# A change to a kernel

A Trainium2 kernel in Tile for eight cores. Each change is traced through the code before it is run; then its result is given, and at the end why.

## The inputs

From the reference program:

~~~python
D_MODEL = 1024
BATCH = 1
SEQ = 1024
DEPTH = 2
N_A = DEPTH // 2
N_B = DEPTH - N_A
HEAD_DIM = 64
N_HEADS = D_MODEL // HEAD_DIM
N_META = 16
BLOCK = 128
PAD = BLOCK - N_META
D_DECAY_LORA = max(32, int(round(1.8 * D_MODEL ** 0.5 / 32)) * 32)
D_AAA_LORA = max(32, int(round(1.8 * D_MODEL ** 0.5 / 32)) * 32)
D_MV_LORA = max(32, int(round(1.3 * D_MODEL ** 0.5 / 32)) * 32)
D_GATE_LORA = max(32, int(round(0.6 * D_MODEL ** 0.8 / 32)) * 32)
D_FF = int(math.ceil(8 * D_MODEL / 3 / 256)) * 256
CONV_WIDTH = 3
GN_EPS = 64e-5
RMS_EPS = 1e-6
kernel_name = "yoco_rwkv7_stickbreaking_hybrid"
~~~

The reference program's inputs, by name, type and shape, before any split over the cores:

~~~text
x: bfloat16 [1, 1024, 1024]
meta_tokens: bfloat16 [16, 1024]
norm_mix_g: bfloat16 [2, 1024]
norm_ffn_g: bfloat16 [2, 1024]
ffn_up: bfloat16 [2, 1024, 5632]
ffn_conv_w: bfloat16 [2, 3, 5632]
ffn_conv_b: bfloat16 [2, 5632]
ffn_down: bfloat16 [2, 2816, 1024]
rw_mix: bfloat16 [1, 6, 1024]
rw_wr: bfloat16 [1, 1024, 1024]
rw_wk: bfloat16 [1, 1024, 1024]
rw_wv: bfloat16 [1, 1024, 1024]
rw_wo: bfloat16 [1, 1024, 1024]
rw_w0: bfloat16 [1, 1024]
rw_w1: bfloat16 [1, 1024, 64]
rw_w2: bfloat16 [1, 64, 1024]
rw_a0: bfloat16 [1, 1024]
rw_a1: bfloat16 [1, 1024, 64]
rw_a2: bfloat16 [1, 64, 1024]
rw_g1: bfloat16 [1, 1024, 160]
rw_g2: bfloat16 [1, 160, 1024]
rw_kk: bfloat16 [1, 1024]
rw_ka: bfloat16 [1, 1024]
rw_rk: bfloat16 [1, 16, 64]
rw_lnx_g: bfloat16 [1, 1024]
rw_lnx_b: bfloat16 [1, 1024]
rw_v0: bfloat16 [0, 1024]
rw_v1: bfloat16 [0, 1024, 32]
rw_v2: bfloat16 [0, 32, 1024]
kv_norm_g: bfloat16 [1024]
sb_wk: bfloat16 [1024, 1024]
sb_wv: bfloat16 [1024, 1024]
sb_wq: bfloat16 [1, 1024, 1024]
sb_wo: bfloat16 [1, 1024, 1024]
final_norm_g: bfloat16 [1024]
~~~

## The kernel

This version passes the check below. Parts that the changes do not touch are left out, as marked.

~~~python
from contextlib import ExitStack
import numpy as np
import concourse.bass as bass
from concourse import mybir
from concourse.kernels.custom_comms.mesh import tile_mesh_alltoall_device, tile_mesh_allgather_device
AF = mybir.ActivationFunctionType
OP = mybir.AluOpType
BF = mybir.dt.bfloat16
HF = mybir.dt.float16
F32 = mybir.dt.float32
G8 = [list(range(8))]
L, D, NM, T, NC_ = 1040, 1024, 16, 130, 8
E0 = T + 4
E1 = T + 2
FF, F2 = 2816, 5632
C = 64
NCH = 17
LP = NCH * C
NPAIR = 9
LN2 = float(np.log(2.0))
GN_EPS, RMS_EPS = 64e-5, 1e-6
def input_shard_spec():
    ax = ("core_a", "core_b", "hbm")
    return {
        "rw_kk": (None, ax),
        "rw_ka": (None, ax),
        "rw_rk": (None, ax, None),
        "rw_lnx_g": (None, ax),
        "rw_lnx_b": (None, ax),
    }
# ... lines 31 to 33 left out
    same = (p // 64) == (c // 64)
# ... lines 35 to 38 left out
    bones = same.astype(np.float32)
# ... lines 40 to 50 left out
def kernel(tc, ins, outs):
    nc = tc.nc
    V, A, P, PE = nc.vector, nc.scalar, nc.gpsimd, nc.tensor
# ... lines 54 to 56 left out
    def evac(out, in_):
        flip[0] ^= 1
        if flip[0]:
            A.copy(out, in_)
        else:
            V.tensor_copy(out, in_)
# ... lines 63 to 65 left out
    wpool = tc.sbuf_pool(name="wpool", bufs=12)
    with cpool as cp, wpool as wp:
        def slab_rows(w2d, k0, n=4, gate=None, gate_fn=None):
            t = wp.tile([128, 4, 1024], BF, name="slab", tag="slab")
            if gate is not None:
                (gate_fn or P.tensor_copy)(t[0:1, 0, 0:1], gate)
            nc.sync.dma_start(out=t[:, 0:n, :], in_=w2d[k0 * 128:(k0 + n) * 128, :].rearrange("(k p) n -> p k n", p=128))
            return t
        def slab_cols(w2d, c0):
            t = wp.tile([128, 8, 512], BF, name="slabc", tag="slab")
            nc.sync.dma_start(out=t[:], in_=w2d[:, c0:c0 + 512].rearrange("(k p) n -> p k n", p=128))
            return t
        def two(w2d, gate=None, gate_fn=None):
            return [slab_rows(w2d, 0, gate=gate, gate_fn=gate_fn), slab_rows(w2d, 4)]
        def ksl(slabs, kt, m):
            return slabs[kt // 4][:, kt % 4, m * 128:(m + 1) * 128]
        cst = cp.tile([128, cnp.shape[1]], HF, name="cst")
        A.dma_start(out=cst[:, 0:128], in_=cdram[:, 0:128])
        A.preload_act_table_set("natural_log_exp_and_others")
        def cc(name):
            o, n = coff[name]
            return cst[:, o:o + n]
        ident = cc("ident")
        identb = cp.tile([128, 128], BF, name="identb")
        V.tensor_copy(identb[:], ident)
        ones = cp.tile([128, 128], BF, name="ones")
        V.memset(ones[:], 1.0)
        mb = cp.tile([128, E0], BF, name="mb")
        V.memset(mb[:], 1.0)
        V.memset(mb[:, 0:2], 0.0)
        epsr = cp.tile([128, 1], F32, name="epsr")
        V.memset(epsr[:], RMS_EPS)
        epsg = cp.tile([128, 1], F32, name="epsg")
        V.memset(epsg[:], GN_EPS)
        bkk = cp.tile([128, 1], F32, name="bkk")
        V.memset(bkk[:], 10.0 * LN2)
        H = cp.tile([128, 8, E0], F32, name="H")
        VT = cp.tile([128, 112], F32, name="VT")
        CV = [cp.tile([128, 4, 44], F32, name=f"CV{i}") for i in range(2)]
        YG = cp.tile([128, 4 + LP], HF, name="YG")
# ... lines 106 to 108 left out
        rcv = {}
        for nme in "kvrg":
            rcv[nme] = rp.tile([128, LP], HF, name=f"r_{nme}")
            P.memset(rcv[nme][:, L:LP], 0.0)
        rwa = rp.tile([128, 2, LP], HF, name="r_wa")
# ... lines 114 to 116 left out
        AR = p1.tile([128, 2, LP], BF, name="AR")
        ARc = AR[:].rearrange("p a (c s) -> p a c s", s=C)
        PP = p1.tile([128, NCH, C + 1], F32, name="PP")
        aF = p1.tile([128, NCH, C], HF, name="aF")
        bt = p1.tile([128, NCH, C], BF, name="bt")
        kt = p1.tile([128, NCH, C], BF, name="kt")
        bh = p1.tile([128, NCH, C], HF, name="bh")
        kh = p1.tile([128, NCH, C], HF, name="kh")
        bvb = p1.tile([128, LP], HF, name="bvb")
        SS = p1.tile([128, NCH + 1, C], HF, name="SS")
        SBD = p1.tile([128, NCH, 128], HF, name="SBD")
        GT = p1.tile([128, NCH, 128], HF, name="GT")
# ... lines 129 to 132 left out
        pieces = [(0, 512), (512, 512), (1024, 64)]
        ET = mybir.EngineType
        with tc.sbuf_pool(name="p0", bufs=1) as sp, tc.psum_pool(name="q0", bufs=8) as pp, tc.manual_schedule(engines={ET.PE, ET.Activation, ET.DVE, ET.SP}):
            def bank(dt=F32):
                return pp.tile([128, 512 if dt is F32 else 1024], dt, name="bk", tag="bk")
            xa = sp.tile([128, 1024], BF, name="xa")
            xm = sp.tile([22, 1024], BF, name="xm")
            offx = nc.s_assert_within(pid * T - 20 * s1, 0, 890, skip_runtime_bounds_check_because="core 0 starts at 0, core 7 at 890")
            xin = ins["x"][0]
            vA = sp.tile([64, 128], BF, name="vA")
            vB = sp.tile([37, 128], BF, name="vB")
# ... lines 144 to 148 left out
            w1t = sp.tile([128, 8, 64], BF, name="w1t")
            a1t = sp.tile([128, 8, 64], BF, name="a1t")
            g1t = sp.tile([128, 8, 160], BF, name="g1t")
            w2t = sp.tile([65, 1024], BF, name="w2t")
            a2t = sp.tile([65, 1024], BF, name="a2t")
            g2a = sp.tile([128, 1024], BF, name="g2a")
            g2b = sp.tile([32, 1024], BF, name="g2b")
# ... lines 156 to 166 left out
            def vec(nm, r0, n):
                nc.sync.dma_start(out=vB[r0:r0 + n, :], in_=ins[nm][:].flatten().rearrange("(r p) -> r p", p=128))
# ... lines 169 to 171 left out
            for nm, r0, n in (("norm_ffn_g", 0, 16), ("kv_norm_g", 16, 8), ("final_norm_g", 24, 8)):
                vec(nm, r0, n)
            wv.append(slab_rows(ins["rw_wv"][0], 4))
            nc.sync.dma_start(out=g2a[:], in_=ins["rw_g2"][0, 0:128, :])
            nc.sync.dma_start(out=g2b[:], in_=ins["rw_g2"][0, 128:160, :])
            cvr = sp.tile([88, 2, 2, 128], BF, name="cvr")
            for l in range(2):
                nc.sync.dma_start(out=cvr[:, l, 0, :], in_=ins["ffn_conv_w"][l, 0:2, :].flatten().rearrange("(r p) -> r p", p=128))
                nc.sync.dma_start(out=cvr[0:44, l, 1, :], in_=ins["ffn_conv_w"][l, 2, :].rearrange("(r p) -> r p", p=128))
                nc.sync.dma_start(out=cvr[44:88, l, 1, :], in_=ins["ffn_conv_b"][l, :].rearrange("(r p) -> r p", p=128))
            P.memset(kh[:], 1.0)
            P.memset(kh[:, :, 0:1], 0.0)
# ... lines 184 to 189 left out
            vt = sp.tile([128, 64], F32, name="vt")
            vtb = sp.tile([128, 64], BF, name="vtb")
# ... lines 192 to 194 left out
            sq = sp.tile([128, 1024], BF, name="sq")
            ss = sp.tile([128, 2], F32, name="ss")
            V.memset(ss[:], 1.0)
            A.activation(sq[:], xa[:], AF.Square, accum_out=ss[:, 0:1])
            nm_ = sp.tile([22, 1024], HF, name="nm_")
            V.scalar_tensor_tensor(nm_[:], xm[:], 1.0, xm[:], OP.mult, OP.mult, accum_out=ss[0:22, 1:2])
            rs = sp.tile([128, 2], F32, name="rs")
            A.activation(rs[:], ss[:], AF.Ln, scale=1.0 / D, bias=epsr[:])
            A.activation(rs[:], rs[:], AF.Exp, scale=-0.5)
            na = sp.tile([128, 1024], HF, name="na")
            V.tensor_scalar(na[:], xa[:], rs[:, 0:1], None, OP.mult)
            V.tensor_scalar(nm_[:], xm[:], rs[0:22, 1:2], None, OP.mult)
            def vb(i, n, k=8):
                return vtb[:, i:i + k].unsqueeze(2).to_broadcast([128, k, n])
            xpn = sp.tile([128, 8, 154], HF, name="xpn")
            V.memset(xpn[:, :, 0:4], 0.0)
            b2 = bank(HF)
            for k in range(8):
                PE.transpose(b2[:, k * 22:(k + 1) * 22], nm_[:, k * 128:(k + 1) * 128], ident[0:22, 0:22])
            for q in range(2):
                b = bank(HF)
                for k in range(4 * q, 4 * q + 4):
                    PE.transpose(b[:, (k % 4) * 128:(k % 4 + 1) * 128], na[:, k * 128:(k + 1) * 128], ident)
                if q == 0:
                    V.tensor_tensor(xpn[:, 0:4, 20:148], b[:, 0:512].rearrange("p (k t) -> p k t", k=4), vb(0, 128, 4), OP.mult)
                else:
                    for k in range(4, 8):
                        A.activation(xpn[:, k, 20:148], b[:, (k % 4) * 128:(k % 4 + 1) * 128], AF.Copy, scale=vt[:, k:k + 1])
            b2v = b2[:, 0:176].rearrange("p (k t) -> p k t", k=8)
            V.tensor_tensor(xpn[:, :, 148:154], b2v[:, :, 0:6], vb(0, 6), OP.mult)
            V.tensor_tensor(xpn[:, :, 4:20], b2v[:, :, 6:22], vb(0, 16), OP.mult)
            off = 20 * s1
            ng = sp.tile([128, 8, T], HF, name="ng")
            dx = sp.tile([128, 8, T], HF, name="dx")
            V.tensor_copy(ng[:], xpn[:, :, bass.ds(off + 4, T)])
            V.tensor_tensor(dx[:], xpn[:, :, bass.ds(off + 3, T)], ng[:], OP.subtract)
            def mix_tile():
                return sp.tile([128, 8, T], HF, name="mx", tag="mx", bufs=4)
            def mixed_v(i):
                m = mix_tile()
                for k in range(8):
                    V.scalar_tensor_tensor(m[:, k, :], dx[:, k, :], vt[:, 16 + 8 * i + k:17 + 8 * i + k], ng[:, k, :], OP.mult, OP.add)
                return m
            def mixed_a(i):
                m = mix_tile()
                for k in range(8):
                    A.activation(m[:, k, :], dx[:, k, :], AF.Copy, scale=vt[:, 16 + 8 * i + k:17 + 8 * i + k])
                V.tensor_tensor(m[:], m[:], ng[:], OP.add)
                return m
            def mixed_p(i):
                m = mix_tile()
                P.tensor_tensor(m[:], dx[:], vb(16 + 8 * i, T), OP.mult)
                P.tensor_tensor(m[:], m[:], ng[:], OP.add)
                return m
            sndt = [wp.tile([128, 4096], HF, name="slabh", tag="slab") for _ in range(2)]
            snd = {}
            swa = sndt[0][:, 0:16 * T].rearrange("p (a k t) -> p a k t", k=8, a=2)
            for i, nme in enumerate("krvg"):
                o = 16 * T if i == 0 else (i - 1) * 8 * T
                snd[nme] = sndt[1 if i else 0][:, o:o + 8 * T].rearrange("p (k t) -> p k t", k=8)
            def a2a(nme):
                tile_mesh_alltoall_device(tc, by8(rcv[nme]), snd[nme], replica_groups=G8)
            xg = mixed_p(5)
            xw = mixed_v(1)
            xaa = mixed_a(4)
            b = bank()
            for k in range(8):
                PE.matmul(b[0:64, 0:T], w1t[:, k, :], xw[:, k, :], start=(k == 0), stop=(k == 7))
            b2 = bank()
            for k in range(8):
                PE.matmul(b2[0:64, 0:T], a1t[:, k, :], xaa[:, k, :], start=(k == 0), stop=(k == 7))
            tw = sp.tile([65, T], HF, name="tw")
            ta = sp.tile([65, T], HF, name="ta")
            V.memset(tw[64:65, :], 1.0)
            V.memset(ta[64:65, :], 1.0)
            A.activation(tw[0:64, :], b[0:64, 0:T], AF.Tanh)
            A.copy(ta[0:64, :], b2[0:64, 0:T])
            xk = mixed_v(2)
            for ia, (nme, w2, tt, sc) in enumerate((("w", w2t, tw, -0.5 * float(np.exp(-0.5))), ("a", a2t, ta, -0.5))):
                tmp = sp.tile([128, 8, T], F32, name="tmp", bufs=2)
# ... lines 275 to 283 left out
            for k in range(8):
                PE.matmul(b[:, 0:T], g1t[:, k, 0:128], xg[:, k, :], start=(k == 0), stop=(k == 7))
            b2 = bank()
            for k in range(8):
                PE.matmul(b2[0:32, 0:T], g1t[:, k, 128:160], xg[:, k, :], start=(k == 0), stop=(k == 7))
            tg1 = sp.tile([128, T], HF, name="tg1")
            tg2 = sp.tile([32, T], HF, name="tg2")
            A.activation(tg1[:], b[:, 0:T], AF.Tanh, scale=0.5)
            A.activation(tg2[:], b2[0:32, 0:T], AF.Tanh, scale=0.5)
            A.preload_act_table_set("natural_log_exp_and_others")
            P.tensor_scalar(tg1[:], tg1[:], 0.5, 0.5, OP.mult, OP.add)
# ... lines 295 to 297 left out
            def proj(dst, slabs, src, g0=0, g1=3):
                for g in range(g0, g1):
                    m0, n = 3 * g, min(3, 8 - 3 * g)
                    b = bank()
                    for j in range(n):
                        for k in range(8):
                            PE.matmul(b[:, j * T:(j + 1) * T], ksl(slabs, k, m0 + j), src[:, k, :], start=(k == 0), stop=(k == 7))
                    evac(dst[:, m0:m0 + n, :], b[:, 0:n * T].rearrange("p (m t) -> p m t", m=n))
            proj(snd["k"], wk, xk)
            a2a("k")
            xpr = sp.tile([128, 8, 154], BF, name="xpr")
            P.memset(xpr[:, :, 0:4], 0.0)
            b = bank(BF)
            for k in range(8):
                PE.transpose(b[:, k * 128:(k + 1) * 128], xa[:, k * 128:(k + 1) * 128], identb[:])
            b2 = bank(BF)
            for k in range(8):
                PE.transpose(b2[:, k * 22:(k + 1) * 22], xm[:, k * 128:(k + 1) * 128], identb[0:22, 0:22])
            A.copy(xpr[:, :, 20:148], b[:].rearrange("p (k t) -> p k t", k=8))
            b2v = b2[:, 0:176].rearrange("p (k t) -> p k t", k=8)
            A.copy(xpr[:, :, 148:154], b2v[:, :, 0:6])
            A.copy(xpr[:, :, 4:20], b2v[:, :, 6:22])
            P.tensor_copy(H[:], xpr[:, :, bass.ds(off, E0)])
            b = bank(BF)
# ... lines 322 to 324 left out
            cum = wp.tile([128, 2048], F32, name="slabf", tag="slab")[:, 0:LP]
            Pinv = wp.tile([128, 2048], F32, name="slabf", tag="slab")[:, 0:LP].rearrange("p (c s) -> p c s", s=C)
            rn = wp.tile([128, 2048], F32, name="slabf", tag="slab")[:, 0:LP]
            hb = wp.tile([128, 4096], HF, name="slabh", tag="slab")
# ... lines 329 to 335 left out
            kam = sp.tile([128, 2], F32, name="kam")
# ... lines 337 to 342 left out
            k2 = sp.tile([128, NCH, C], HF, name="k2")
            V.memset(fl(k2)[:, L:LP], 0.0)
            V.tensor_tensor(by8(fl(k2)), by8(rcv["k"]), by8(fl(t1)), OP.mult)
            ksq = bt
            A.activation(fl(ksq), rcv["k"][:], AF.Square, scale=kkv)
            V.tensor_tensor(Ph, Pinv, PP[:, :, C:C + 1].to_broadcast([128, NCH, C]), OP.mult)
            proj(snd["v"], wv, xv, 0, 1)
            for o, n in pieces:
                b = bank()
                PE.matmul(b[:, 0:n], cc("bones"), fl(ksq)[:, o:o + n], start=True, stop=True)
                V.tensor_scalar(rn[:, o:o + n], b[:, 0:n], 1e-24, float(2.0 ** 20), OP.max, OP.mult)
            A.activation(rn, rn, AF.Ln)
# ... lines 355 to 358 left out
            a2a("v")
            V.scalar_tensor_tensor(kkn.rearrange("p c s -> p (c s)"), rcv["k"][:], kkv, rn, OP.mult, OP.mult)
            V.tensor_tensor(by8(nbf), by8(kknf), by8(rwa[:, 1, :]), OP.mult)
            V.tensor_tensor(aF[:], kkn, PP[:, :, 0:C], OP.mult)
            V.tensor_tensor(bt[:], nb, Pinv, OP.mult)
            A.copy(ARc[:, 0], aF[:])
            P.tensor_tensor(bh[:], nb, Ph, OP.mult)
            for g in range(3):
                m0, n = 3 * g, min(3, 8 - 3 * g)
                b = bank()
                for j in range(n):
                    PE.matmul(b[:, j * T:(j + 1) * T], g2a[:, (m0 + j) * 128:(m0 + j + 1) * 128], tg1[:], start=True, stop=False)
                    PE.matmul(b[:, j * T:(j + 1) * T], g2b[:, (m0 + j) * 128:(m0 + j + 1) * 128], tg2[:], start=False, stop=True)
                A.copy(snd["g"][:, m0:m0 + n, :], b[:, 0:n * T].rearrange("p (m t) -> p m t", m=n))
            a2a("g")
            V.tensor_tensor(ARc[:, 1], rv["r"], PP[:, :, 1:C + 1], OP.mult)
            for l in range(2):
                b = bank(BF)
                PE.transpose(b[:, 0:88], cvr[:, l, 0, :], identb[0:88, 0:88])
                PE.transpose(b[:, 88:176], cvr[:, l, 1, :], identb[0:88, 0:88])
                A.copy(CV[l][:], b[:, 0:176].rearrange("p (a m) -> p a m", a=4))
            P.tensor_tensor(ch(bvb), rv["r"], k2[:], OP.mult)
            brk = p1.tile([128, 128], HF, name="brk")
            V.tensor_scalar(brk[:], cc("bones"), rkv, None, OP.mult)
            mones = p1.tile([128, 128], HF, name="mones")
            V.tensor_scalar(mones[:], cc("bones"), 1.0 / 64, None, OP.mult)
            wo0 = two(ins["rw_wo"][0], rcv["g"][0:1, 0:1], A.copy)
        with ExitStack():
            np_ = [128] * 8 + [64]
            flat = lambda t: t[:].rearrange("p c s -> p (c s)")
            btf, ktf, bhf, khf, aFf = flat(bt), flat(kt), flat(bh), flat(kh), flat(aF)
            with tc.sbuf_pool(name="p1b", bufs=5) as st, tc.psum_pool(name="q1b", bufs=8) as pp:
                def b1(dt=F32):
                    return pp.tile([128, 512 if dt is F32 else 1024], dt, name="b1", tag="b1")
                def b2(i=None):
                    return [pp.tile([128, 512], F32, name="b2", tag="b1") for _ in range(2)]
                load = {"A": 0.0, "V": 0.0}
                def ev(out, in_, cols):
                    ca, cv = load["A"] + cols * 0.83 + 190, load["V"] + cols * 1.04 + 130
                    if ca <= cv:
                        load["A"] = ca
                        A.copy(out, in_)
                    else:
                        load["V"] = cv
                        V.tensor_copy(out, in_)
                def scan_chunk(c, TM, UW):
                    par = c % 2
                    rs_ = slice(64 * par, 64 * par + 64)
                    if c < NCH - 1:
                        b = b1()
                        for h in range(2):
                            hs = slice(64 * h, 64 * h + 64)
                            PE.matmul(b[hs, 0:64], TM[rs_, 2, hs], UW[rs_, h, 0:64], start=True, stop=False, skip_group_check=True)
                            PE.matmul(b[hs, 0:64], TM[rs_, 3, hs], TM[rs_, 0, hs], start=False, stop=False, skip_group_check=True)
                        PE.matmul(b[:, 0:64], GT[:, c, :], SS[:, c, :], start=False, stop=True, skip_group_check=True)
                        V.scalar_tensor_tensor(SS[:, c + 1, :], SS[:, c, :], PP[:, c, C:C + 1], b[:, 0:64], OP.mult, OP.add)
                        load["V"] += 200
                    P.tensor_copy(SBD[0:64, c, 0:64], SS[0:64, c, :])
                    P.tensor_copy(SBD[64:128, c, 64:128], SS[64:128, c, :])
                def finish(g, y):
                    o, n = pieces[g]
                    mu = b1()
                    PE.matmul(mu[:, 0:n], mones[:], y[:, 0:n], start=True, stop=True)
                    V.tensor_tensor(y[:, 0:n], y[:, 0:n], mu[:, 0:n], OP.subtract)
                    y2 = st.tile([128, 512], BF, name="y2", bufs=1)
                    A.activation(y2[:, 0:n], y[:, 0:n], AF.Square)
                    yield
                    bb = b1()
                    PE.matmul(bb[:, 0:n], brk[:], bvb[:, o:o + n], start=True, stop=True)
                    bo = st.tile([128, 512], HF, name="bo", bufs=1)
                    V.tensor_tensor(bo[:, 0:n], bb[:, 0:n], rcv["v"][:, o:o + n], OP.mult)
                    va = b1()
                    PE.matmul(va[:, 0:n], mones[:], y2[:, 0:n], start=True, stop=True)
                    rs2 = st.tile([128, 512], F32, name="rs2", bufs=1)
                    A.activation(rs2[:, 0:n], va[:, 0:n], AF.Ln, bias=epsg[:])
                    rs3 = st.tile([128, 512], HF, name="rs3", bufs=1)
                    A.activation(rs3[:, 0:n], rs2[:, 0:n], AF.Exp, scale=-0.5)
                    yield
                    V.scalar_tensor_tensor(y[:, 0:n], y[:, 0:n], lgv, rs3[:, 0:n], OP.mult, OP.mult)
                    V.scalar_tensor_tensor(y[:, 0:n], bo[:, 0:n], lbv, y[:, 0:n], OP.add, OP.add)
                    P.tensor_tensor(YG[:, 4 + o:4 + o + n], y[:, 0:n], rcv["g"][:, o:o + n], OP.mult)
                ys = [None] * 3
                def pair(p):
                    n = np_[p]
                    t0 = 128 * p
                    nch = n // 64
                    idn = ident[0:n, 0:n]
                    MK = st.tile([128, 2, 512], HF, name="MK", bufs=7)
                    MA = st.tile([128, 2, 128], HF, name="MA", bufs=4)
                    b = b2()
                    bA = b1()
                    for h in range(2):
                        hs = slice(64 * h, 64 * h + 64)
                        ar = AR[hs, :, t0:t0 + n]
                        bv = b[h][0:n, :].rearrange("p (a t) -> p a t", a=4)
                        PE.matmul(bv[:, 0:2, 0:n], btf[hs, t0:t0 + n], ar, start=True, stop=True)
                        PE.matmul(bv[:, 2:4, 0:n], ktf[hs, t0:t0 + n], ar, start=True, stop=True)
                    mk4 = MK[:].rearrange("p h (a t) -> p h a t", a=4)
                    mskv = cc("mask")[:, 0:512].rearrange("p (a t) -> p a t", a=4)
                    for h in range(2):
                        V.tensor_tensor(mk4[0:n, h, :, 0:n], b[h][0:n, :].rearrange("p (a t) -> p a t", a=4)[:, :, 0:n], mskv[0:n, :, 0:n], OP.mult)
                    bAs = [bA, b1()]
                    for h in range(2):
                        hs = slice(64 * h, 64 * h + 64)
                        PE.matmul(bAs[h][0:n, 0:n], AR[hs, 0, t0:t0 + n], btf[hs, t0:t0 + n], start=True, stop=True)
                        V.tensor_tensor(MA[0:n, h, 0:n], bAs[h][0:n, 0:n], cc("mask")[0:n, 512:512 + n], OP.mult)
                    load["V"] += 1800
                    mk = [[MK[0:n, h, o:o + n] for o in range(0, 512, 128)] + [MA[0:n, h, 0:n]] for h in range(2)]
                    yield
                    TM = st.tile([128, 4, 128], HF, name="TM", bufs=7)
                    b = b1(HF)
                    for i, src in enumerate((rcv["v"][:, t0:t0 + n], aFf[:, t0:t0 + n], bhf[:, t0:t0 + n], khf[:, t0:t0 + n])):
                        PE.transpose(b[0:n, i * 128:(i + 1) * 128], src, ident)
                    ev(TM[0:n], b[0:n, 0:512].rearrange("p (a c) -> p a c", a=4), 512)
                    full = n == 128
                    def npev(b, lo, hi):
                        t = st.tile([128, 2, 320], HF, name="NP", bufs=10)
                        if full:
                            for h in range(2):
                                ev(t[:, h, lo:hi], b[h][:, lo:hi], hi - lo)
                        else:
                            for h in range(2):
                                for o in range(lo, 256, 128):
                                    ev(t[0:n, h, o:o + n], b[h][0:n, o:o + n], n)
                                ev(t[0:n, h, 256:320], b[h][0:n, 256:320], 64)
                        return t
                    b = b2()
                    for h in range(2):
                        PE.matmul(b[h][0:n, 0:n], mk[h][0], mk[h][4], start=True, stop=True)
                        PE.matmul(b[h][0:n, 128:128 + n], mk[h][4], mk[h][0], start=True, stop=True)
                        PE.matmul(b[h][0:n, 256:320], idn, cc("i64")[0:n, :], start=True, stop=False)
                        for o in range(0, n, 64):
                            PE.matmul(b[h][0:n, 256:320], idn, mk[h][0][:, o:o + 64], start=False, stop=(o + 64 == n))
                    cur = npev(b, 0, 320)
                    yield
                    for it in range(1, 5):
                        b = b2()
                        last = it == 4
                        for h in range(2):
                            Pm, PT, TT = cur[0:n, h, 0:n], cur[0:n, h, 128:128 + n], cur[0:n, h, 256:320]
                            o = 128 if last else 0
                            PE.matmul(b[h][0:n, o:o + n], PT, Pm, start=True, stop=True)
                            if full and not last:
                                PE.matmul(b[h][:, 128:320], Pm, cur[:, h, 128:320], start=True, stop=False, skip_group_check=True)
                            else:
                                if not last:
                                    PE.matmul(b[h][0:n, 128:128 + n], Pm, PT, start=True, stop=True)
                                PE.matmul(b[h][0:n, 256:320], Pm, TT, start=True, stop=False, skip_group_check=True)
                            PE.matmul(b[h][0:n, 256:320], idn, TT, start=False, stop=True, skip_group_check=True)
                        cur = npev(b, 128 if last else 0, 320)
                        yield
                    b = b2()
                    TF = st.tile([128, 2, 128], HF, name="TF", bufs=4)
                    Xv = st.tile([128, 2, 64], HF, name="Xv", bufs=4)
                    UW = st.tile([128, 2, 128], HF, name="UW", bufs=7)
                    for h in range(2):
                        Pm, TT = cur[0:n, h, 128:128 + n], cur[0:n, h, 256:320]
                        PE.matmul(b[h][0:n, 0:64], Pm, TT, start=True, stop=False)
                        PE.matmul(b[h][0:n, 0:64], idn, TT, start=False, stop=True)
                        PE.matmul(b[h][0:n, 128:192], mk[h][2], TM[0:n, 0, 64 * h:64 * h + 64], start=True, stop=True)
                    for h in range(2):
                        V.tensor_tensor(TF[0:n, h, 0:n].rearrange("p (a t) -> p a t", t=64), b[h][0:n, 0:64].unsqueeze(1).to_broadcast([n, n // 64, 64]), cc("bones")[0:n, 0:n].rearrange("p (a t) -> p a t", t=64), OP.mult)
                    load["V"] += 500
                    for h in range(2):
                        ev(Xv[0:n, h, :], b[h][0:n, 128:192], 64)
                    yield
                    b = b1()
                    for h in range(2):
                        o = h * 128
                        PE.matmul(b[0:n, o:o + 64], TF[0:n, h, 0:n], Xv[0:n, h, :], start=True, stop=True)
                        PE.matmul(b[0:n, o + 64:o + 128], TF[0:n, h, 0:n], TM[0:n, 1, 64 * h:64 * h + 64], start=True, stop=True)
                    ev(UW[0:n, :, :], b[0:n, 0:256].rearrange("p (a t) -> p a t", a=2), 256)
                    yield
                    if 2 * p < NCH - 1:
                        b = b2()
                        for par in range(2):
                            rs_ = slice(64 * par, 64 * par + 64)
                            for h in range(2):
                                hs = slice(64 * h, 64 * h + 64)
                                PE.matmul(b[par][hs, 0:64], UW[rs_, h, 64:128], TM[rs_, 2, hs], start=True, stop=True)
                        for h in range(2):
                            hs = slice(64 * h, 64 * h + 64)
                            for par in range(2):
                                ev(GT[hs, 2 * p + par, hs], b[par][hs, 0:64], 64)
                    bq = b1()
                    for h in range(2):
                        hs = slice(64 * h, 64 * h + 64)
                        PE.matmul(bq[hs, 0:n], UW[0:n, h, 64:128], mk[h][1], start=True, stop=True)
                    Qt = st.tile([128, 128], HF, name="Qt", bufs=7)
                    V.tensor_tensor(Qt[:, 0:n], bq[:, 0:n], AR[:, 1, t0:t0 + n], OP.add)
                    load["V"] += 260
                    yield
                    for c in range(2 * p, 2 * p + nch):
                        scan_chunk(c, TM, UW)
                        yield
                    g = p // 4
                    if p % 4 == 0:
                        ys[g] = st.tile([128, 512], HF, name="ysb", bufs=3)
                    b = b1()
                    o = (p % 4) * 128
                    for h in range(2):
                        hs = slice(64 * h, 64 * h + 64)
                        PE.matmul(b[hs, 0:n], UW[0:n, h, 0:64], mk[h][1], start=True, stop=False, skip_group_check=True)
                        PE.matmul(b[hs, 0:n], TM[0:n, 0, hs], mk[h][3], start=False, stop=False, skip_group_check=True)
                    for j in range(nch):
                        PE.matmul(b[:, 64 * j:64 * j + 64], SBD[:, 2 * p + j, :], Qt[:, 64 * j:64 * j + 64], start=False, stop=(j == nch - 1), skip_group_check=True)
                    ev(ys[g][:, o:o + n], b[:, 0:n], n)
                    if p % 4 == 3 or p == NPAIR - 1:
                        yield
                        yield from finish(g, ys[g])
                live, nxt, tick = [], 0, 0
                while live or nxt < NPAIR:
                    if nxt < NPAIR and tick % 2 == 0:
                        live.append(pair(nxt))
                        nxt += 1
                    tick += 1
                    for gen in list(live):
                        try:
                            next(gen)
                        except StopIteration:
                            live.remove(gen)
        p1stack.close()
        rstack.close()
        def a2a_tokens(sp, src_ap, ne, name):
            snd = sp.tile([128, 8, ne], HF, name="snd" + name)
            V.tensor_copy(snd[:], src_ap)
            r = sp.tile([128, 8, ne], HF, name="rcv" + name)
            tile_mesh_alltoall_device(tc, r[:], snd[:], replica_groups=G8)
            return r
        def windows(buf, start, ne):
            a = buf[:, start:start + ne].unsqueeze(1).to_broadcast([128, 8, ne])
            return bass.AP(a.tensor, a.offset, [a.ap[0], [T, 8], [1, ne]])
        def add_proj(sp, bank, slabs, src, hv, ne):
            for g in range(3):
                m0, n = 3 * g, min(3, 8 - 3 * g)
                b = bank()
                for j in range(n):
                    for k in range(8):
                        PE.matmul(b[:, j * ne:(j + 1) * ne], ksl(slabs, k, m0 + j), src[:, k, :], start=(k == 0), stop=(k == 7))
                V.tensor_tensor(hv[:, m0:m0 + n, :], hv[:, m0:m0 + n, :], b[:, 0:n * ne].rearrange("p (m t) -> p m t", m=n), OP.add)
        def rstd(sp, bank, hv, ne):
            b = bank()
            sq = sp.tile([128, 8, E0], BF, name="sqn")
            for q in range(2):
                A.activation(sq[:, 4 * q:4 * q + 4, 0:ne], hv[:, 4 * q:4 * q + 4, :], AF.Square)
                for k in range(4 * q, 4 * q + 4):
                    PE.matmul(b[:, 0:ne], ones[:], sq[:, k, 0:ne], start=(k == 0), stop=(k == 7))
            r = sp.tile([128, E0], F32, name="rstd")
            A.activation(r[:, 0:ne], b[:, 0:ne], AF.Ln, scale=1.0 / D, bias=epsr[:])
            A.activation(r[:, 0:ne], r[:, 0:ne], AF.Exp, scale=-0.5)
            return r
        def normed(out, hv, r, gi, ne):
            for k in range(8):
                V.scalar_tensor_tensor(out[:, k, :], hv[:, k, :], VT[:, gi + k:gi + k + 1], r[:, 0:ne], OP.mult, OP.mult)
        def ffn(lay, hv, ne, mask):
            no = ne - 2
            up, dn = ins["ffn_up"][lay], ins["ffn_down"][lay]
            cb = {}
            for i in (0, 5, 6, 1, 7, 2, 8, 3, 9, 4, 10):
                cb[i] = slab_cols(up, 512 * i)
            dsl = [slab_rows(dn, 4 * i, min(4, 22 - 4 * i)) for i in range(6)]
            with tc.sbuf_pool(name="ff", bufs=1) as sp, tc.psum_pool(name="fq", bufs=5) as pp:
                def bank():
                    return pp.tile([128, 512], F32, name="bk", tag="bk")
# ... lines 623 to 625 left out
                hn = sp.tile([128, 8, ne], HF, name="hn")
                normed(hn, hv, r, 16 + 8 * lay, ne)
                act = sp.tile([128, 22, no], HF, name="act")
                acc = [pp.tile([128, 512], F32, name=f"acc{i}", bufs=1) for i in range(3)]
                w = CV[lay]
                def conv(m):
                    b = bank()
                    for k in range(8):
                        PE.matmul(b[:, 0:ne], cb[m // 4][:, k, (m % 4) * 128:(m % 4) * 128 + 128], hn[:, k, :], start=(k == 0), stop=(k == 7))
                    t = sp.tile([128, no], F32, name="cv", bufs=6)
                    A.activation(t[:], b[:, 2:ne], AF.Identity, scale=w[:, 2, m:m + 1], bias=w[:, 3, m:m + 1])
                    V.scalar_tensor_tensor(t[:], b[:, 1:ne - 1], w[:, 1, m:m + 1], t[:], OP.mult, OP.add)
                    V.scalar_tensor_tensor(t[:], b[:, 0:no], w[:, 0, m:m + 1], t[:], OP.mult, OP.add)
                    return t
                for i in range(22):
                    tg = conv(i)
                    tv = conv(22 + i)
                    sg = sp.tile([128, no], F32, name="sg", bufs=4)
                    A.activation(sg[:], tg[:], AF.Silu)
                    V.tensor_tensor(act[:, i, :], sg[:], tv[:], OP.mult)
                    for m in range(8):
                        PE.matmul(acc[m // 3][:, (m % 3) * no:(m % 3) * no + no], dsl[i // 4][:, i % 4, m * 128:(m + 1) * 128], act[:, i, :], start=(i == 0 and m % 3 == 0), stop=(i == 21), skip_group_check=True)
                ho = hv[:, :, 2:ne]
                for g in range(3):
# ... lines 650 to 652 left out
        with tc.sbuf_pool(name="w0", bufs=1) as sp, tc.psum_pool(name="w0q", bufs=4) as pp:
            bank = lambda: pp.tile([128, 512], F32, name="bk", tag="bk")
            yr = a2a_tokens(sp, windows(YG, 0, E0), E0, "y")
            add_proj(sp, bank, wo0, yr, H, E0)
        h2 = ffn(0, H, E0, None)
        wsb = {"k": two(ins["sb_wk"]), "v": two(ins["sb_wv"]), "q": two(ins["sb_wq"][0])}
        rstack = ExitStack()
        rp = rstack.enter_context(tc.sbuf_pool(name="rcv1", bufs=1))
        rcv = {n: rp.tile([128, L], HF, name=f"r1_{n}") for n in "kvq"}
        with tc.sbuf_pool(name="qk", bufs=1) as sp, tc.psum_pool(name="qkp", bufs=4) as pp:
            bank = lambda: pp.tile([128, 512], F32, name="bk", tag="bk")
            ho = h2[:, :, 2:E1]
            r = rstd(sp, bank, ho, T)
            xkv = sp.tile([128, 8, T], HF, name="xkv")
            xq = sp.tile([128, 8, T], HF, name="xq")
            normed(xkv, ho, r, 32, T)
            normed(xq, ho, r, 8, T)
            for nme, src in (("k", xkv), ("q", xq), ("v", xkv)):
                dst = sp.tile([128, 8, T], HF, name="s1" + nme)
                for g in range(3):
# ... lines 673 to 678 left out
                    if nme == "q":
                        A.mul(dst[:, m0:m0 + n, :], bv, 0.125)
                    else:
                        evac(dst[:, m0:m0 + n, :], bv)
                tile_mesh_alltoall_device(tc, rcv[nme][:].rearrange("p (r t) -> p r t", r=8), dst[:], replica_groups=G8)
        wo1 = two(ins["sb_wo"][0], rcv["v"][0:1, 0:1])
        groups = [(0, 384), (384, 384), (768, 272)]
        OG = rp.tile([128, 2 + L], HF, name="OG")
        V.memset(OG[:, 0:2], 0.0)
        with tc.sbuf_pool(name="at", bufs=1) as sp, tc.psum_pool(name="atq", bufs=3) as pp:
            vtok = sp.tile([128, 9, 128], HF, name="vtok")
            for g in range(2):
                ks = range(8 * g, min(9, 8 * g + 8))
                b = pp.tile([128, 1024], HF, name="O", bufs=2)
                for k in ks:
                    n = min(128, L - 128 * k)
                    PE.transpose(b[0:n, (k % 8) * 128:(k % 8) * 128 + 128], rcv["v"][:, 128 * k:128 * k + n], ident)
                n = 128 if g == 0 else 16
                V.tensor_copy(vtok[0:n, ks[0]:ks[-1] + 1, :], b[0:n, 0:128 * len(ks)].rearrange("p (k c) -> p k c", c=128))
            am2 = cc("am").unsqueeze(1).to_broadcast([128, 2, 128])
            units = {}
            for q0, qn in groups:
                for kb in range((q0 + qn - 1) // 128, -1, -1):
# ... lines 702 to 706 left out
                    z = pp.tile([128, 2, 512], F32, name="z2")
                    for h in range(2):
                        hs = slice(64 * h, 64 * h + 64)
                        PE.matmul(z[0:kn, h, 0:n], rcv["k"][hs, 128 * kb:128 * kb + kn], rcv["q"][hs, qs:qs + n], start=True, stop=True)
                    s32 = sp.tile([128, 2, 384], F32, name="s32", bufs=3)
                    A.activation(s32[0:kn, :, 0:n], z[0:kn, :, 0:n], AF.Softplus)
                    ls = sp.tile([128, 2, n], HF, name=f"ls{q0}_{kb}")
                    sb_ = sp.tile([128, 2, n], HF, name=f"sb{q0}_{kb}")
                    V.tensor_tensor(ls[0:kn], z[0:kn, :, 0:n], s32[0:kn, :, 0:n], OP.subtract)
                    if diag:
                        P.tensor_tensor(sb_[0:kn, :, 0:dn_], s32[0:kn, :, 0:dn_], am2[0:kn, :, 0:dn_], OP.mult)
                        if n > dn_:
                            P.tensor_copy(sb_[0:kn, :, dn_:n], s32[0:kn, :, dn_:n])
                    else:
                        P.tensor_copy(sb_[0:kn], s32[0:kn, :, 0:n])
                    units[q0, kb] = (kn, qs, n, diag, dn_, ls, sb_)
            state = []
            for q0, qn in groups:
                state.append(dict(q0=q0, qn=qn, kbs=list(range((q0 + qn - 1) // 128, -1, -1)), first=True))
            def step(sd):
                q0, qn = sd["q0"], sd["qn"]
                if sd["first"]:
                    sd["D"] = pp.tile([128, 2, 512], F32, name="z2")
                    sd["O"] = pp.tile([128, 512], F32, name="O", bufs=2)
                kb = sd["kbs"].pop(0)
                kn, qs, n, diag, dn_, ls, sb_ = units[q0, kb]
                Dt, O = sd["D"], sd["O"]
                c0 = qs - q0
                for h in range(2):
                    PE.matmul(Dt[:, h, c0:qn], cc("nst")[0:kn, :], sb_[0:kn, h, :], start=sd["first"], stop=True, skip_group_check=True)
                e = sp.tile([128, 2, 384], F32, name="e", bufs=3)
                V.tensor_tensor(e[0:kn, :, 0:n], Dt[0:kn, :, c0:qn], ls[0:kn], OP.add)
                if kb > 0:
                    for h in range(2):
                        PE.matmul(Dt[:, h, c0:qn], cc("nstc")[0:kn, :], sb_[0:kn, h, :], start=False, stop=True, skip_group_check=True)
                wt = sp.tile([128, 2, 384], HF, name="wt", bufs=3)
                A.activation(wt[0:kn, :, 0:n], e[0:kn, :, 0:n], AF.Exp)
                if diag:
                    P.tensor_tensor(wt[0:kn, :, 0:dn_], wt[0:kn, :, 0:dn_], am2[0:kn, :, 0:dn_], OP.mult)
                for h in range(2):
                    hs = slice(64 * h, 64 * h + 64)
                    PE.matmul(O[hs, c0:qn], vtok[0:kn, kb, hs], wt[0:kn, h, 0:n], start=sd["first"], stop=True, skip_group_check=True)
                sd["first"] = False
                if not sd["kbs"]:
                    evac(OG[:, 2 + q0:2 + q0 + qn], O[:, 0:qn])
                    return False
                return True
            live = [state[2], state[1]]
            rest = [state[0]]
            while live:
                nl = []
                for sd in live:
                    if step(sd):
                        nl.append(sd)
                    elif rest:
                        nl.append(rest.pop(0))
                live = nl
        with tc.sbuf_pool(name="w1", bufs=1) as sp, tc.psum_pool(name="w1q", bufs=4) as pp:
            bank = lambda: pp.tile([128, 512], F32, name="bk", tag="bk")
# ... lines 766 to 768 left out
        mb1 = cp.tile([128, E1], BF, name="mb1")
        V.tensor_copy(mb1[:], mb[:, bass.ds(2 * s1, E1)])
        h4 = ffn(1, h2, E1, mb1[:])
        with tc.sbuf_pool(name="fin", bufs=1) as sp, tc.psum_pool(name="finq", bufs=4) as pp:
            bank = lambda dt=F32: pp.tile([128, 512 if dt is F32 else 1024], dt, name="bk", tag="bk")
            r = rstd(sp, bank, h4, T)
            fn = sp.tile([128, 8, T], BF, name="fn")
            normed(fn, h4, r, 40, T)
            om = sp.tile([128, 1024], BF, name="om")
            o2 = sp.tile([2, 1024], BF, name="o2")
            b, b2 = bank(BF), bank(BF)
            for k in range(8):
                PE.transpose(b[:, k * 128:(k + 1) * 128], fn[:, k, 0:128], identb[:])
                PE.transpose(b2[0:2, k * 128:(k + 1) * 128], fn[:, k, 128:130], identb[:])
            V.tensor_copy(om[:], b[:])
            A.copy(o2[:], b2[0:2, :])
            ga = sp.tile([128, 8, 1024], BF, name="ga")
            g2_ = sp.tile([2, 8, 1024], BF, name="g2_")
# ... lines 787 to 790 left out
            for r_ in range(1, 8):
                (nc.sync if r_ % 2 else A).dma_start(out=out[130 * r_ - 16:130 * r_ + 112, :], in_=ga[:, r_, :])
            for r_ in range(8):
                (nc.sync if r_ % 2 else A).dma_start(out=out[130 * r_ + 112:130 * r_ + 114, :], in_=g2_[:, r_, :])
~~~

## The check

Each version is built for the chip and then run in the instruction-level simulator with its race detector on. The run must end, and the outputs must be finite and agree with the reference within bounds. A version can fail by a data race, a semaphore race, a deadlock, NaN or inf, wrong values, a read of memory that it has not written, or a refusal by the build. The simulator fills memory that was never written with NaN and refuses most reads of bytes that still belong to an earlier tile. Tile gives a tile its slot at its first write; tiles of one tag take their slots in the order in which the code first writes them, while other ready work may be reordered; a deadlock over slots is found when the kernel is built. The race detector takes semaphore waits and drains, with what follows from them, as order. Queue order serves between TensorE's matmuls and transposes, except in the row-tile case below; on another engine it does not order a compute instruction's write after an earlier compute instruction's read, whatever the distance. It also counts as data races, when nothing orders them, two engines on one PSUM bank and 32-partition quadrant, reads included; two matmuls from different row tiles of one tiling mode into one bank and quadrant; and two Pool instructions in which different Q7 cores both read or both write the same 16 partitions, the cores being counted from each operand's start partition. A wait on an engine's compute instruction covers its earlier compute instructions. Most reads of SBUF or PSUM bytes last written under another tensor's name are refused, padding included.

## Change 1, to the kernel above

~~~diff
--- before.py
+++ after.py
@@ -568,7 +568,7 @@
                         yield from finish(g, ys[g])
                 live, nxt, tick = [], 0, 0
                 while live or nxt < NPAIR:
-                    if nxt < NPAIR and tick % 2 == 0:
+                    if nxt < NPAIR and True:
                         live.append(pair(nxt))
                         nxt += 1
                     tick += 1
~~~

### Trace

1. The diff has one hunk. `if nxt < NPAIR and tick % 2 == 0:` becomes `if nxt < NPAIR and True:`, so a `pair` generator starts on every tick instead of every second tick. No shape or index changes. What moves is the code order of all first writes and last reads in the pair loop: tags MK(7), MA(4), TM(7), NP(10), TF(4), Xv(4), UW(7), Qt(7), ysb(3), the single buffers in `finish`, and the 8 PSUM banks of tag "b1".

2. Segments of one generator, cut at each `yield`:
   - 0: scores, MK, MA.
   - 1: TM and the first NP.
   - 2 to 5: the four `it` rounds.
   - 6: TF and Xv. 7: UW. 8: GT and Qt.
   - 9 and 10: the two scans. 11: the output matmuls into `ys`.
   - Pairs 3, 7 and 8 go on into `finish`.

   The new generator is appended before `for gen in list(live)`, so pair p runs segment t-p at tick t. Before the change, pair p ran segment t-2p.

3. Does the state recurrence still come in order? Pair 0 scans chunk 0 at tick 9 and chunk 1 at tick 10. Pair 1 scans chunk 2 at tick 10, after pair 0 because `live` is oldest first, and chunk 3 at tick 11. Pair 8 scans chunk 16 at tick 17, after pair 7 scans chunk 15 in that tick. `SS[:, c + 1, :]` is therefore always written in code before it is read. This suspicion closes.

4. Do the short-lived tags hold? MA is written in segment 0 and last read in segment 1 through `mk[h][4]`, so about two pairs overlap against 4 slots. NP is read one segment after its write, with five written per tick in steady state, against 10 slots. TF and Xv live from 6 to 7. UW is first written in 7 and last read in 11, so pair p+7 writes it at p+14, after p+11. Qt lives from 8 to 11 and also fits. ysb has exactly three tiles. These close.

5. Does MK hold? It is written in segment 0 by `V.tensor_tensor(mk4[0:n, h, :, 0:n], ...)`. Its last reads are in segment 11: `PE.matmul(b[hs, 0:n], UW[0:n, h, 0:64], mk[h][1], ...)` and `PE.matmul(b[hs, 0:n], TM[0:n, 0, hs], mk[h][3], ...)`. With `bufs=7`, the MK of pair 7 takes the slot of pair 0.
   - Before: pair 7 starts at tick 14 and pair 0 runs segment 11 at tick 11, so the slot is freed earlier in code.
   - After: pair 7 starts at tick 7, while pair 0 reaches segment 11 only at tick 11.

   The new write precedes the last read of the old tile in code. That alone is not a cycle if the scheduler may run pair 0 ahead, so the remaining dependencies decide.

6. Can pair 0 reach segment 11 while pair 7 waits for MK? Every PSUM tile here shares `tag="b1"`, from both `b1` and `b2`. At tick 7 the score matmuls of pair 7 fill two banks that stay held, since their reader is the blocked MK write. At tick 8 pair 7 runs segment 1: `PE.matmul(b[h][0:n, 0:n], mk[h][0], mk[h][4], ...)` is the first write of its next two PSUM tiles, and `mk[h][0]` is the MK of pair 7. That first write cannot happen before MK is filled.

7. Pair 0 needs later tiles of the same tag: the `b = b1()` of `scan_chunk` at ticks 9 and 10, and the `b = b1()` of segment 11 at tick 11. First writes within a tag follow code order, so these cannot be written before the tick 8 tiles of pair 7. The circle is closed: MK of pair 7 waits for segment 11 of pair 0; segment 11 waits for a PSUM tile ordered behind segment 1 of pair 7; that segment waits for MK of pair 7. Eight free banks would not help, because order blocks rather than count.

8. TM shows the same trouble: it is written in segment 1, last read in segment 11, and has `bufs=7`. Pair 7 writes it at tick 8, against the last read by pair 0 at tick 11. Its transposed bank stays held until `ev(TM[0:n], ...)` can run, which adds pressure to tag "b1".

9. Weighing: the recurrence and the short-lived tags close, and no new access lacks dependency tracking. The slot cycle of steps 5 to 7 follows from the code order and the slot counts on every schedule. Scheduling cannot complete, so a deadlock reported at build is forecast, before any value is computed.

Verdict before the run: it deadlocks (chance of passing: 3 in 100).

### Result

The version deadlocked.

~~~text
concourse.bass_interp.DeadlockException: Deadlock detected!
Tile MK_1254 (needed by I-1263, InstTensorTensor from kernel.py::459) is waiting for a slot of tag 'MK' (without tag= or offset=, a tile's tag is its name) of pool 'p1b' (bufs=7); all of that tag's slots are held by MK_1054, MK_1151, MK_754, MK_792, MK_841, MK_901, MK_972.
Tile TM_1350 (needed by I-1356, InstTensorCopy from kernel.py::403) is waiting for a slot of tag 'TM' (without tag= or offset=, a tile's tag is its name) of pool 'p1b' (bufs=7); all of that tag's slots are held by TM_1032, TM_1129, TM_1232, TM_770, TM_819, TM_879, TM_950.
Tile slabc_2213 (needed by I-2214, InstDMACopy from kernel.py::76) is waiting for a slot of tag 'slab' of pool 'wpool' (bufs=12); all of that tag's slots are held by slab_740, slab_743, slabc_2193, slabc_2195, slabc_2197, slabc_2199, slabc_2201, slabc_2203, slabc_2205, slabc_2207, slabc_2209, slabc_2211.
If the tiles on a line above must be live at the same time, raise bufs= for their tag or give some of them another tag.
Core 0, ins I-1359, InstMatmult from kernel.py::487 deadlocked waiting for instruction I-1263, InstTensorTensor from kernel.py::459 to complete in instruction I-1359
Core 0, ins I-1360, InstMatmult from kernel.py::488 deadlocked waiting for instruction I-1263, InstTensorTensor from kernel.py::459 to complete in instruction I-1360
Core 0, ins I-1360, InstMatmult from kernel.py::488 deadlocked waiting for instruction I-1359, InstMatmult from kernel.py::487 to start in instruction I-1360
Core 0, ins I-1361, InstMatmult from kernel.py::489 deadlocked waiting for instruction I-1359, InstMatmult from kernel.py::487 to start in instruction I-1361
Core 0, ins I-1361, InstMatmult from kernel.py::489 deadlocked waiting for instruction I-1360, InstMatmult from kernel.py::488 to start in instruction I-1361
[cut]
~~~

## Trying a fix

Steps 5 to 7 found it: MK_1254 is the MK of pair 7, blocked by seven holders at line 459. Step 8 covers TM_1350; the slab line likely follows. MK and TM each need nine slots, one per pair, paid for by slots that other tags no longer need.

~~~diff
--- before.py
+++ after.py
@@ -444,6 +444,6 @@
                     nch = n // 64
                     idn = ident[0:n, 0:n]
-                    MK = st.tile([128, 2, 512], HF, name="MK", bufs=7)
-                    MA = st.tile([128, 2, 128], HF, name="MA", bufs=4)
+                    MK = st.tile([128, 2, 512], HF, name="MK", bufs=9)
+                    MA = st.tile([128, 2, 128], HF, name="MA", bufs=2)
                     b = b2()
                     bA = b1()
@@ -466,5 +466,5 @@
                     mk = [[MK[0:n, h, o:o + n] for o in range(0, 512, 128)] + [MA[0:n, h, 0:n]] for h in range(2)]
                     yield
-                    TM = st.tile([128, 4, 128], HF, name="TM", bufs=7)
+                    TM = st.tile([128, 4, 128], HF, name="TM", bufs=9)
                     b = b1(HF)
                     for i, src in enumerate((rcv["v"][:, t0:t0 + n], aFf[:, t0:t0 + n], bhf[:, t0:t0 + n], khf[:, t0:t0 + n])):
@@ -473,5 +473,5 @@
                     full = n == 128
                     def npev(b, lo, hi):
-                        t = st.tile([128, 2, 320], HF, name="NP", bufs=10)
+                        t = st.tile([128, 2, 320], HF, name="NP", bufs=8)
                         if full:
                             for h in range(2):
@@ -511,5 +511,5 @@
                     TF = st.tile([128, 2, 128], HF, name="TF", bufs=4)
                     Xv = st.tile([128, 2, 64], HF, name="Xv", bufs=4)
-                    UW = st.tile([128, 2, 128], HF, name="UW", bufs=7)
+                    UW = st.tile([128, 2, 128], HF, name="UW", bufs=4)
                     for h in range(2):
                         Pm, TT = cur[0:n, h, 128:128 + n], cur[0:n, h, 256:320]
@@ -545,5 +545,5 @@
                         hs = slice(64 * h, 64 * h + 64)
                         PE.matmul(bq[hs, 0:n], UW[0:n, h, 64:128], mk[h][1], start=True, stop=True)
-                    Qt = st.tile([128, 128], HF, name="Qt", bufs=7)
+                    Qt = st.tile([128, 128], HF, name="Qt", bufs=3)
                     V.tensor_tensor(Qt[:, 0:n], bq[:, 0:n], AR[:, 1, t0:t0 + n], OP.add)
                     load["V"] += 260
~~~

Nine slots give every pair its own MK and TM. They add 6144 bytes per partition; MA 2, NP 8, UW 4 and Qt 3 release the same 6144, so space is unchanged. In code order those tags need 1, 5, 4 and 3. In `finish`, pair 8 now overlaps pair 7 on y2, bo and rs3, but pair 7 needs no PSUM tile ordered behind the blocked writes. The main risk is a scheduling or race effect of the exact counts. Chance of passing: 86 in 100.

The patched version passed the check.

The run confirms that the patched version passes; it was not run on a chip. It cures the fault: every pair still starts on its own tick. It gives up spare slots, since MA, NP, UW and Qt drop to 2, 8, 4 and 3, which leaves less room to run ahead. Those cuts and the space sum behind them were not tested apart. The single-buffered y2, bo and rs3 passed unchanged, so nothing else needs mending.

## Why change 1 failed

The trace and the try had the cause right. The deciding rule is the check's: tiles of one tag are first written in code order, whatever slots are free. The lifetimes and slot counts come from the code. Before the change, `tick % 2 == 0` protected MK and TM: pair 7 started at tick 14, after pair 0's last reads at tick 11, and pair 8 at tick 16, after pair 1's at tick 13.

On a chip. The build stops while the instructions are being ordered, so no program exists and nothing reaches a chip.

The trace in hindsight. The forecast of the trace was right. Steps 5 to 7 decided it, and the tick arithmetic of steps 2, 3 and 5 holds for the pairs that it is used on. Step 2's segment list does not fit pair 8, which scans only one chunk: its output is in segment 10 and its `finish` begins in segment 11. Step 6 calls the NP product "the first write of its next two PSUM tiles"; after the two score banks, the two `bAs` tiles and the `b1(HF)` transpose tile come first. The cycle stands without that count. Step 4's "about two pairs overlap" is one too many for MA: in each tick the older pair reads its MA before the new pair writes its own, so one is live in code order, as the try counts. The message lists TM_1350 as waiting, as step 8 expects. It does not show that seven TM slots alone would deadlock: the circle through MK already keeps pair 0 from its segment 11, and the patch raised both tags together.

Step 9's "the short-lived tags close" covers more than was traced. The `bufs=1` tiles of `finish` were left out: pairs 7 and 8 both write y2 at tick 19, while pair 7's y2 is read at tick 20. The failing build did not settle this. The patched version keeps those ticks and single buffers and passes, because pair 7's remaining PSUM tiles are not ordered behind anything that the blocked y2 write holds back.

To carry over. When generators are started more often, recount for each tag the tick of the tile `bufs` later against the tick of the last read. Within one tick, count the older pair first. Then check whether that last read, or anything it depends on, needs a tile whose first write is ordered behind one that the blocked pair cannot make, or a slot that the blocked pair holds.
